# A change to a kernel

A Trainium2 kernel in raw Bass. Each change is traced through the code before it is run; then its result is given, and at the end why.

## The inputs

From the reference program:

~~~python
D_MODEL = 1024
BATCH = 1
SEQ = 512
DEPTH = 1
EPS = 1e-6
D_FF = 2816
MLA_HEADS = 8
QK_NOPE = 64
QK_ROPE = 32
V_DIM = 64
Q_LORA = 384
KV_LORA = 256
ROPE_THETA = 10000.0
DIL_PATTERNS = ((128, 1), (512, 4), (2048, 16))
DIL_GROUPS = len(DIL_PATTERNS)
DIL_HEADS_PER_GROUP = 8
DIL_HEADS = DIL_GROUPS * DIL_HEADS_PER_GROUP
DIL_HEAD_DIM = 64
MAX_DIL = max(r for _, r in DIL_PATTERNS)
NUM_BUCKETS = 32
MAX_DISTANCE = 2048
BLK = 128
MLA_WIDTH = MLA_HEADS * V_DIM
DIL_WIDTH = DIL_HEADS_PER_GROUP * DIL_HEAD_DIM
IN_SIZES = (Q_LORA, KV_LORA, QK_ROPE,
            DIL_HEADS * DIL_HEAD_DIM, DIL_HEADS * DIL_HEAD_DIM, DIL_HEADS * DIL_HEAD_DIM,
            D_MODEL, D_MODEL)
D_IN = int(sum(IN_SIZES))
IN_OFFSETS = tuple(int(v) for v in np.cumsum(IN_SIZES)[:-1])
NEG_INF = -1e30
kernel_name = "hybrid_mla_dilated_gated_macaron"
_drawn_inputs = setup_inputs
def setup_inputs(seed: int = 0) -> dict:
    key = jax.random.key(seed)
    ks = jax.random.split(key, 24)
    def w(k, shape, fan_in):
        return jax.random.normal(k, shape, jnp.float32) * (fan_in ** -0.5)
    def gain(k, shape):
        return 1.0 + 0.02 * jax.random.normal(k, shape, jnp.float32)
    x = jax.random.normal(ks[0], (BATCH, SEQ, D_MODEL), jnp.float32)
    offset = jax.random.randint(ks[1], (BATCH, 1), 0, 4096, dtype=jnp.int32)
    positions = offset + jnp.arange(SEQ, dtype=jnp.int32)[None, :]
    L = DEPTH
    return {
        "x": x,
        "positions": positions,
        "rel_bias": 0.5 * jax.random.normal(ks[2], (NUM_BUCKETS, DIL_HEADS), jnp.float32),
        "norm_final": gain(ks[3], (D_MODEL,)),
        "ffn1_norm": gain(ks[4], (L, D_MODEL)),
        "ffn1_w_gate": w(ks[5], (L, D_MODEL, D_FF), D_MODEL),
        "ffn1_w_up": w(ks[6], (L, D_MODEL, D_FF), D_MODEL),
        "ffn1_w_down": w(ks[7], (L, D_FF, D_MODEL), D_FF),
        "mix_norm": gain(ks[8], (L, D_MODEL)),
        "w_in": w(ks[9], (L, D_MODEL, D_IN), D_MODEL),
        "b_gate": 0.01 * jax.random.normal(ks[10], (L, 2 * D_MODEL), jnp.float32),
        "q_norm": gain(ks[11], (L, Q_LORA)),
        "w_uq": w(ks[12], (L, Q_LORA, MLA_HEADS * (QK_NOPE + QK_ROPE)), Q_LORA),
        "kv_norm": gain(ks[13], (L, KV_LORA)),
        "w_ukv": w(ks[14], (L, KV_LORA, MLA_HEADS * (QK_NOPE + V_DIM)), KV_LORA),
        "w_br_mla": w(ks[15], (L, MLA_WIDTH, D_MODEL), MLA_WIDTH),
        "w_br_dil": w(ks[16], (L, DIL_WIDTH, D_MODEL), DIL_WIDTH),
        "w_out": w(ks[17], (L, D_MODEL, D_MODEL), D_MODEL),
        "ffn2_norm": gain(ks[18], (L, D_MODEL)),
        "ffn2_w_gate": w(ks[19], (L, D_MODEL, D_FF), D_MODEL),
        "ffn2_w_up": w(ks[20], (L, D_MODEL, D_FF), D_MODEL),
        "ffn2_w_down": w(ks[21], (L, D_FF, D_MODEL), D_FF),
    }
def setup_inputs(seed=0):
    import zlib
    import numpy as np
    out = dict(_drawn_inputs(seed))
    spreads = {}
    factors = {'norm_final': 8.997,
     'ffn1_norm': 6.653,
     'mix_norm': 8.0,
     'b_gate': 64.0,
     'q_norm': 8.0,
     'kv_norm': 8.0,
     'ffn2_norm': 20.25}
    for name, (base, spread) in spreads.items():
        noise = np.random.default_rng([zlib.crc32(name.encode()), seed]).standard_normal(out[name].shape)
        drawn = base * np.exp(spread * noise) if base else spread * noise
        out[name] = __import__('jax').numpy.asarray(drawn.astype(out[name].dtype))
    for name, factor in factors.items():
        out[name] = (out[name] * factor).astype(out[name].dtype)
    return out
~~~

## The kernel

This version passes the check below. Parts that the changes do not touch are left out, as marked.

~~~python
import math
from contextlib import ExitStack
import concourse.bass as bass
import numpy as np
from concourse import mybir
F32 = mybir.dt.float32
F32R = mybir.dt.float32r
I32 = mybir.dt.int32
ALU = mybir.AluOpType
ACT = mybir.ActivationFunctionType
AX = mybir.AxisListType
P = 128
SEQ = 512
BLOCKS = SEQ // P
D_MODEL = 1024
KM = D_MODEL // P
D_FF = 2816
KF = D_FF // P
EPS = 1e-6
MLA_HEADS, QK_NOPE, QK_ROPE, V_DIM = 8, 64, 32, 64
QK_DIM = QK_NOPE + QK_ROPE
Q_LORA, KV_LORA = 384, 256
KQ, KKV = Q_LORA // P, KV_LORA // P
ROPE_THETA = 10000.0
GROUPS, GROUP_HEADS, HEAD_DIM = 3, 8, 64
PAIRS = GROUP_HEADS // 2
DIL_QKV = GROUPS * GROUP_HEADS * HEAD_DIM
NUM_BUCKETS, MAX_DISTANCE = 32, 2048
STRIDES = (1, 4, 16)
NEG_INF = -1e30
MLA_SCALE = QK_DIM ** -0.5
DIL_SCALE = HEAD_DIM ** -0.5
def _few_bits(value, bits, parts):
    out = []
    for _ in range(parts - 1):
        unit = 2.0 ** (math.floor(math.log2(value)) + 1 - bits)
        out.append(math.floor(value / unit) * unit)
        value -= out[-1]
    return out + [value]
TWO_PI = _few_bits(2 * math.pi, 9, 4)
IN_KV = Q_LORA
IN_ROPE = IN_KV + KV_LORA
IN_Q = IN_ROPE + QK_ROPE
IN_K = IN_Q + DIL_QKV
IN_V = IN_K + DIL_QKV
IN_GATES = IN_V + DIL_QKV
TILES = 8
HALF = TILES // 2
RAW, SPLIT = 4, 2
DOWN_PARTS = ((0, 8), (8, 15), (15, 22))
LORA_TILES = KQ + KKV
UP_BANKS = 4
UP_SAFE = 4
PIECES = {}
CHUNKS = {}
def _lay_out_stream():
    n = c = 0
    for name, pieces, chunks in (
# ... lines 59 to 66 left out
def first_chunk(h):
    return CHUNKS["mla"] + max(3 * h, 1)
def gate_chunk(h):
    return CHUNKS["mla"] + 3 * h + 5
LATENTS = (KQ, KQ + 1, None, 0, 1, 2)
LATENT_COUNT = (0, 1, None, 2, 3, 4)
C_IDENT, C_ONES, C_EXPAND, C_FOLD = 0, P, 2 * P, 2 * P + SEQ
C_MOD = C_FOLD + SEQ
C_DIV = C_MOD + BLOCKS
C_CAUSAL = C_DIV + BLOCKS
C_FREQ = C_CAUSAL + P
C_TURN, C_PHASE, C_SIGN, C_EPS = C_FREQ + 1, C_FREQ + 2, C_FREQ + 3, C_FREQ + 4
C_END = C_FREQ + 5
G_FFN1, G_MIX, G_FFN2, G_FINAL, G_Q, G_KV = 0, KM, 2 * KM, 3 * KM, 4 * KM, 4 * KM + KQ
G_BIAS = G_KV + KKV
G_END = G_BIAS + 2 * KM
# ... lines 83 to 85 left out
def t5_bucket(distance):
    exact = NUM_BUCKETS // 2
    d = np.maximum(distance, 1).astype(np.float32)
    scaled = np.log(d / np.float32(exact)) / np.float32(math.log(MAX_DISTANCE / exact))
    large = exact + (scaled * np.float32(NUM_BUCKETS - exact)).astype(np.int32)
    return np.where(distance < exact, distance, np.minimum(large, NUM_BUCKETS - 1))
# ... lines 92 to 121 left out
def decoder_layer(nc, x_t, positions, rel_bias, gains_in, tables, onehot_in, mask_in, ffn, w_latent, w_lora_up,
# ... lines 123 to 125 left out
    def sb(name, shape, dt=F32):
        return ctx.enter_context(nc.sbuf_tensor(name, shape, dt))
    def shared(name, shape, dt=F32):
        manager = nc.sbuf_tensor(name, shape, dt)
        held.append(manager)
        return manager.__enter__()
    def give_back(n):
        for _ in range(n):
            held.pop().__exit__(None, None, None)
    def sem(name):
        return ctx.enter_context(nc.semaphore(name))
    with ctx:
        x = sb("x", [P, KM, SEQ])
        act_hi = sb("act_hi", [P, KM, SEQ], F32R)
        act_lo = sb("act_lo", [P, KM, SEQ], F32R)
# ... lines 141 to 144 left out
        gains = sb("gains", [P, G_END])
        half_bias = sb("half_bias", [P, 2 * KM])
        rstd = sb("rstd", [P, SEQ])
        sumsq = sb("sumsq", [P, SEQ])
        square = sb("square", [P, SEQ])
        work = sb("work", [P, 4, SEQ])
# ... lines 151 to 168 left out
        t5_row = shared("t5_row", [GROUP_HEADS, T5_END])
# ... lines 170 to 201 left out
        bank = [ctx.enter_context(nc.psum_tensor(f"bank{i}", [P, SEQ], F32)) for i in range(8)]
        raw_loaded = [sem(f"raw_loaded{i}") for i in range(RAW)]
        hi_ready, lo_ready = sem("hi_ready"), sem("lo_ready")
        piece_done = sem("piece_done")
        inner_done, chunk_taken = sem("inner_done"), sem("chunk_taken")
        x_loaded = [sem(f"x_loaded{k}") for k in range(KM)]
        gains_loaded, scalars_loaded = sem("gains_loaded"), sem("scalars_loaded")
        position_loaded = sem("position_loaded")
        const_loaded, table_loaded = sem("const_loaded"), sem("table_loaded")
        act_rounded, act_split = sem("act_rounded"), sem("act_split")
        squared, sumsq_added = sem("squared"), sem("sumsq_added")
        norm_full, root_ready, rstd_ready = sem("norm_full"), sem("root_ready"), sem("rstd_ready")
        silu_ready, hid_rounded, hid_split = sem("silu_ready"), sem("hid_rounded"), sem("hid_split")
        setup_dve, setup_act, setup_pe = sem("setup_dve"), sem("setup_act"), sem("setup_pe")
        skew_stored, bias_loaded = sem("skew_stored"), sem("bias_loaded")
        own = sem("own")
        gate_ready = sem("gate_ready")
        head_ready, mask_ready = sem("head_ready"), sem("mask_ready")
        mla_scores, mla_max, mla_exp, mla_scaled = sem("mla_scores"), sem("mla_max"), sem("mla_exp"), sem("mla_scaled")
        turned, turned_taken, pv_done = sem("turned"), sem("turned_taken"), sem("pv_done")
# ... lines 222 to 228 left out
        y_ready, stored = sem("y_ready"), sem("stored")
        def load(sp, s, d, source, tiles):
            if s >= RAW:
                sp.wait_ge(lo_ready, s + d - (RAW - 1))
            sp.dma_start(raw[:, s % RAW, 0:tiles * P], source).then_inc(raw_loaded[s % RAW], 16)
        def split_hi(act, s, d, tiles):
            act.wait_ge(raw_loaded[s % RAW], 16 * (s // RAW + 1) + 16 // RAW * d)
            if s >= SPLIT:
                act.wait_ge(piece_done, s + d - (SPLIT - 1))
            nc.scalar.activation(w_hi[:, s % SPLIT, 0:tiles * P], raw[:, s % RAW, 0:tiles * P],
                                 ACT.Copy).then_inc(hi_ready, 1)
        def split_lo(dve, s, d, tiles):
            dve.wait_ge(hi_ready, s + d + 1)
            nc.vector.tensor_tensor(w_lo[:, s % SPLIT, 0:tiles * P], raw[:, s % RAW, 0:tiles * P],
                                    w_hi[:, s % SPLIT, 0:tiles * P].bitcast(F32),
                                    ALU.subtract).then_inc(lo_ready, 1)
        def multiply(s, tiles, out, hi, lo, start=True, stop=True, before=None):
            last = None
            for k, t in enumerate(tiles):
                if before is not None:
                    before(k)
                a = w_hi[:, s % SPLIT, t * P:(t + 1) * P]
                b = w_lo[:, s % SPLIT, t * P:(t + 1) * P]
                first, end = start and k == 0, stop and k == len(tiles) - 1
                nc.tensor.matmul(out, a, hi(k), start=first, stop=False)
                nc.tensor.matmul(out, a, lo(k), start=False, stop=False)
                last = nc.tensor.matmul(out, b, hi(k), start=False, stop=end)
            return last
        def free_chunk(pe, c, banks=2):
            pe.wait_ge(chunk_taken, c + 1 - banks)
        block = ctx.enter_context(nc.Block())
        @block.sync
        def _(sp):
            def load_up_turn(f, turn, i):
                for q in range(4):
                    source = ffn[f][q % 2][bass.ds(2 * (turn + i) + q // 2, 1)]
                    load(sp, PIECES[f"up{f + 1}"] + 4 * turn + q, 4 * i, source.rearrange("a p n -> p (a n)"), TILES)
            def load_down(f):
                with sp.Fori(0, KM // 4) as i:
                    for m in range(4):
                        row = ffn[f][2][bass.ds(4 * i + m, 1)].rearrange("a p n -> p (a n)")
                        for part, (a, b) in enumerate(DOWN_PARTS):
                            load(sp, PIECES[f"down{f + 1}"] + 3 * m + part, 12 * i, row[:, a * P:b * P], b - a)
            def load_ffn(f):
                load_up_turn(f, 0, 0)
                with sp.Fori(0, KF // 2 - 1) as i:
                    load_up_turn(f, 1, i)
                load_down(f)
            load_ffn(0)
            for q in range(6):
                load(sp, PIECES["latent"] + q, 0, w_latent[q], TILES)
            s = PIECES["mla"]
            load(sp, s, 0, w_mla_gates[0], TILES)
            load(sp, s + 1, 0, w_lora_up[0], LORA_TILES)
            with sp.Fori(0, PAIRS - 1) as i:
                for h in range(2):
                    up, gate = (w[bass.ds(2 * i + h + 1, 1)].rearrange("a p n -> p (a n)") for w in (w_lora_up, w_mla_gates))
                    load(sp, s + 2 + 2 * h, 4 * i, up, LORA_TILES)
                    load(sp, s + 3 + 2 * h, 4 * i, gate, TILES)
            load(sp, s + 2 * MLA_HEADS - 2, 0, w_lora_up[MLA_HEADS - 1], LORA_TILES)
            load(sp, s + 2 * MLA_HEADS - 1, 0, w_mla_gates[MLA_HEADS - 1], TILES)
            with sp.Fori(0, PAIRS) as i:
                for q in range(10):
                    load(sp, PIECES["dil"] + q, 12 * i, w_dil[bass.ds(i, 1), q].rearrange("a p n -> p (a n)"), TILES)
                last_gate = w_dil[bass.ds(i, 1), 10].rearrange("a p n -> p (a n)")
                for part in range(2):
                    load(sp, PIECES["dil"] + 10 + part, 12 * i, last_gate[:, part * HALF * P:(part + 1) * HALF * P], HALF)
            for phase, source in (("merge", w_branches), ("out", w_out)):
                with sp.Fori(0, KM // 4) as i:
                    for q in range(4):
                        load(sp, PIECES[phase] + q, 4 * i, source[bass.ds(4 * i + q, 1)].rearrange("a p n -> p (a n)"), TILES)
            load_ffn(1)
            for k in range(KM):
                sp.wait_ge(y_ready, k + 1)
                sp.dma_start(y_t[k], x[:, k, :]).then_inc(stored, 16)
            sp.wait_ge(stored, 16 * KM)
        @block.gpsimd
        def _(pool):
            pool.dma_start(position_i[QK_NOPE:P, :], positions.to_broadcast([P - QK_NOPE, SEQ])).then_inc(position_loaded, 16)
            pool.dma_start(const[:, 0:C_FREQ], tables[:, 0:C_FREQ]).then_inc(const_loaded, 16)
            pool.dma_start(t5_onehot[:, :], onehot_in).then_inc(table_loaded, 16)
            pool.dma_start(t5_mask[:, :], mask_in).then_inc(table_loaded, 16)
            pool.dma_start(t5_rel[:, :], rel_bias).then_inc(table_loaded, 16)
            pool.wait_ge(setup_dve, 1)
            copies = skew.rearrange("h (p n) -> h p n", p=P)[:, :, 0:T5_END]
            row = t5_row[:, :].rearrange("h (a n) -> h a n", a=1).to_broadcast([GROUP_HEADS, P, T5_END])
            pool.dma_start(copies, row).then_inc(skew_stored, 16)
            pool.wait_ge(skew_stored, 16)
            pool.wait_ge(mixed_taken, PAIRS)
            for g, width in enumerate((2 * P, P, P)):
                source = bass.AP(skew.tensor, T5_AT[g] + P - 1,
                                 [[T5_END, P], [P * (T5_END + 1), GROUP_HEADS], [1, width]])
                table = bias0[:, :, :] if g == 0 else bias12[:, g - 1, :, :]
                pool.dma_start(table, source).then_inc(bias_loaded, 16)
        @block.tensor
        def _(pe):
            def norm(k, source, out):
                pe.wait_ge(const_loaded, 16)
                pe.wait_ge(sumsq_added, k)
                nc.tensor.matmul(out, ones, source, start=True, stop=True).then_inc(norm_full, 1)
            def up_turn(f, turn, i, first=False):
                for q in range(4):
                    s = PIECES[f"up{f + 1}"] + 4 * turn + q
                    c = CHUNKS[f"up{f + 1}"] + 4 * turn + q
                    if c >= UP_BANKS:
                        free_chunk(pe, c + 4 * i, UP_BANKS)
                    pe.wait_ge(lo_ready, s + 4 * i + 1)
                    def act_chunk(k):
                        pe.wait_ge(act_split, (0, 2 * KM + KQ + KKV)[f] + k + 1)
                    multiply(s, range(TILES), bank[c % UP_BANKS][:, :], lambda k: act_hi[:, k, :],
                             lambda k: act_lo[:, k, :], before=act_chunk if first and q == 0 else None).then_inc(piece_done, 1)
                    if first and q == 0:
                        norm((KM, 3 * KM + KQ + KKV)[f], sumsq[:, :], bank[7][:, :])
                    if first and f == 0 and q == 1:
                        pe.wait_ge(table_loaded, 48)
                        for g in range(GROUPS):
                            last = nc.tensor.matmul(bank[4 + g][0:GROUP_HEADS, 0:T5_LEN[g]],
                                                    t5_rel[:, g * GROUP_HEADS:(g + 1) * GROUP_HEADS],
                                                    t5_onehot[:, T5_AT[g]:T5_AT[g] + T5_LEN[g]], start=True, stop=True)
                        last.then_inc(setup_pe, 1)
            def down_turn(f, turn, i):
                for m in range(4):
                    c = CHUNKS[f"down{f + 1}"] + 4 * turn + m
                    free_chunk(pe, c + 4 * i)
                    for part, (a, b) in enumerate(DOWN_PARTS):
                        s = PIECES[f"down{f + 1}"] + 12 * turn + 3 * m + part
                        pe.wait_ge(lo_ready, s + 12 * i + 1)
                        pe.wait_ge(hid_split, KF * f + b)
                        multiply(s, range(b - a), bank[c % 2][:, :], lambda k: hid_hi[:, a + k, :],
                                 lambda k: hid_lo[:, a + k, :], start=part == 0, stop=part == 2).then_inc(piece_done, 1)
            def ffn_products(f):
                up_turn(f, 0, 0, first=True)
                with pe.Fori(0, KF // 2 - 1) as i:
                    up_turn(f, 1, i)
                with pe.Fori(0, 2) as i:
                    down_turn(f, 0, i)
            def project(s, d, c, bank_of, before=None):
                free_chunk(pe, c)
                pe.wait_ge(lo_ready, s + d + 1)
                multiply(s, range(TILES), bank_of, lambda k: act_hi[:, k, :], lambda k: act_lo[:, k, :],
                         before=before).then_inc(piece_done, 1)
            ffn_products(0)
            for q in range(6):
                c = CHUNKS["latent"] + q
                project(PIECES["latent"] + q, 0, c, bank[c % 2][:, :],
                        (lambda k: pe.wait_ge(act_split, KM + k + 1)) if q == 0 else None)
                if q == 0:
                    norm(2 * KM, sumsq[:, :], bank[7][:, :])
                if q == 2:
                    norm(2 * KM + KKV, sumsq_kv[:, :], bank[4][:, :])
            def lora(s, d, h, i):
                pe.wait_ge(lo_ready, s + d + 1)
                c = first_chunk(h)
                for part, tiles in enumerate((range(KQ, LORA_TILES), range(KQ))):
                    free_chunk(pe, c + part + 6 * i)
                    base = tiles[0]
                    multiply(s, tiles, bank[(c + part) % 2][:, :], lambda k: lat_hi[:, base + k, :],
                             lambda k: lat_lo[:, base + k, :]).then_inc(piece_done if part else inner_done, 1)
            def turn_values(h, i):
                unit = 4 * h
                for b in range(BLOCKS):
                    last = nc.tensor.transpose(bank[5 + unit % 2][:, b * V_DIM:(b + 1) * V_DIM],
                                               mla_vt[QK_NOPE:P, b * P:(b + 1) * P], ident[QK_NOPE:P, QK_NOPE:P])
                last.then_inc(turned, 1)
# ... lines 393 to 429 left out
                def turn_early(k):
                    if k == 6:
                        turn_probs(h, i, 0)
                        turn_probs(h, i, 1)
# ... lines 434 to 453 left out
            def tokens(g, b):
                return slice(b * P, (b + 1) * P) if g == 0 else slice(b, SEQ, BLOCKS)
# ... lines 456 to 471 left out
            def turn_dil_values(g, i):
                if g:
                    pe.wait_ge(v_taken, g + 3 * i)
                for b in range(BLOCKS):
                    last = nc.tensor.transpose(bank[3][:, b * P:(b + 1) * P], dil_vt[:, g % 2, tokens(g, b)], ident)
                last.then_inc(v_turned, 1)
# ... lines 478 to 507 left out
            with pe.Fori(0, PAIRS) as i:
                s, d, c, e = PIECES["dil"], 12 * i, CHUNKS["dil"], 11 * i
                def dil_project(q):
                    free_chunk(pe, c + e + max(q, 1))
                    pe.wait_ge(lo_ready, s + d + q + 1)
                    multiply(s + q, range(TILES), bank[(c + q) % 2][:, :], lambda k: act_hi[:, k, :],
                             lambda k: act_lo[:, k, :]).then_inc(piece_done, 1)
                def last_gate(part):
                    if part == 0:
                        free_chunk(pe, c + e + 10)
                    pe.wait_ge(lo_ready, s + d + 10 + part + 1)
                    base = part * HALF
                    multiply(s + 10 + part, range(HALF), bank[(c + 10) % 2][:, :], lambda k: act_hi[:, base + k, :],
                             lambda k: act_lo[:, base + k, :], start=part == 0, stop=part == 1).then_inc(piece_done, 1)
                dil_project(0)
                dil_project(1)
# ... lines 524 to 581 left out
            ffn_products(1)
            norm(4 * KM + KQ + KKV, sumsq[:, :], bank[7][:, :])
        @block.scalar
        def _(act):
            act.dma_start(gains[:, :], gains_in).then_inc(gains_loaded, 16)
            act.dma_start(const[:, C_FREQ:C_END], tables[:, C_FREQ:C_END]).then_inc(scalars_loaded, 16)
            for k in range(KM):
                act.dma_start(x[:, k, :], x_t[k]).then_inc(x_loaded[k], 16)
            def round_chunk(k, source, gain, hi):
                if hi is not None:
                    act.wait_ge(gains_loaded, 16)
                    nc.scalar.activation(hi, source, ACT.Copy, scale=gain).then_inc(act_rounded, 1)
                act.wait_ge(gains_loaded, 16)
                if not isinstance(k, int) or k:
                    act.wait_ge(sumsq_added, k)
                nc.scalar.activation(square[:, :], source, ACT.Square).then_inc(squared, 1)
            def root(n, sums, features, out):
                act.wait_ge(scalars_loaded, 16)
                act.wait_ge(norm_full, n + 1)
                nc.scalar.activation(out, sums, ACT.Sqrt, bias=const[:, C_EPS:C_EPS + 1],
                                     scale=1.0 / features).then_inc(root_ready, 1)
            def split_first(q, s, d, step):
                if q != 1:
                    split_hi(act, s + 1, d, TILES)
                if q == 0:
                    split_hi(act, s + 2, d, TILES)
                    step()
            def up_turn(f, turn, i, first=False):
                for q in range(4):
                    s = PIECES[f"up{f + 1}"] + 4 * turn + q
                    c = CHUNKS[f"up{f + 1}"] + 4 * turn + q
                    if first:
                        split_first(q, s, 4 * i, lambda: root((0, 4)[f], bank[7][:, :], D_MODEL, square[:, :]))
                    else:
                        split_hi(act, s + 1, 4 * i, TILES)
                    j = 2 * turn + q // 2
                    act.wait_ge(chunk_taken, c + 4 * i + 1)
                    act.wait_ge(gains_loaded, 16)
                    if q % 2 == 0:
                        nc.scalar.activation(work[:, 1, :], work[:, 0, :], ACT.Silu).then_inc(silu_ready, 1)
                    else:
                        nc.scalar.activation(hid_hi[:, bass.ds(2 * i + j, 1), :],
                                             work[:, 3:4, :], ACT.Copy).then_inc(hid_rounded, 1)
            def down_turn(f, turn, i, gain, final):
                for m in range(4):
                    for part in range(3):
                        s = PIECES[f"down{f + 1}"] + 12 * turn + 3 * m + part
                        if not (final and m == 3 and part == 2):
                            following = DOWN_PARTS[(part + 1) % 3]
                            split_hi(act, s + 1, 12 * i, following[1] - following[0])
                    act.wait_ge(chunk_taken, CHUNKS[f"down{f + 1}"] + 4 * turn + m + 4 * i + 1)
                    k = 4 * turn + m
                    chunk = bass.ds(4 * i + k, 1)
                    before = (KM, 3 * KM + KQ + KKV)[f]
                    if gain is None:
                        round_chunk(4 * i + k + before, x[:, chunk, :], None, None)
                    else:
                        round_chunk(4 * i + k + before, x[:, chunk, :], gains[:, bass.ds(4 * i + k + gain, 1)],
                                    act_hi[:, chunk, :])
            for k in range(KM):
                act.wait_ge(x_loaded[k], 16)
                round_chunk(k, x[:, k, :], gains[:, G_FFN1 + k:G_FFN1 + k + 1], act_hi[:, k, :])
                if k == 0:
                    split_hi(act, 0, 0, TILES)
            nc.scalar.mul(half_bias[:, :], gains[:, G_BIAS:G_BIAS + 2 * KM], 0.5).then_inc(setup_act, 1)
            up_turn(0, 0, 0, first=True)
            with act.Fori(0, KF // 2 - 1) as i:
                up_turn(0, 1, i)
            act.wait_ge(setup_dve, 2)
            nc.scalar.activation(rope[QK_NOPE:P, :], rope[QK_NOPE:P, :], ACT.Sin,
                                 scale=const[QK_NOPE:P, C_SIGN:C_SIGN + 1]).then_inc(setup_act, 1)
            with act.Fori(0, 2) as i:
                down_turn(0, 0, i, G_MIX, False)
            for q in range(6):
                split_first(q, PIECES["latent"] + q, 0, lambda: root(1, bank[7][:, :], D_MODEL, square[:, :]))
# ... lines 657 to 669 left out
            def gate_tanh(c, k):
                act.wait_ge(chunk_taken, c + 1)
                act.wait_ge(setup_act, 1)
                nc.scalar.activation(gates[:, bass.ds(k, 1), :], work[:, 0:1, :], ACT.Tanh,
                                     bias=half_bias[:, bass.ds(k, 1)], scale=0.5).then_inc(gate_ready, 1)
            def take_values(h, i):
                act.wait_ge(turned, 4 * h + 8 * i + 1)
                nc.scalar.copy(mla_v[:, :, :].rearrange("p b n -> p (b n)"),
                               bank[5 + (4 * h) % 2][:, 0:BLOCKS * V_DIM]).then_inc(turned_taken, 1)
            def exponentials(h, i):
                for b, source in enumerate((bank[2][:, 0:P], bank[3][:, 0:2 * P], bank[2][:, P:SEQ], bank[4][:, :])):
                    if b == 0:
                        act.wait_ge(mla_max, h + 2 * i + 1)
                    row = b * (b + 1) // 2
                    nc.scalar.activation(mla_p[:, row * P:(row + b + 1) * P], source, ACT.Exp,
                                         bias=mla_stats[:, 1, b:b + 1], scale=MLA_SCALE,
                                         accum_out=mla_stats[:, 2, b:b + 1]).then_inc(mla_exp, 1)
            def take_probs(h, i):
                for part, width in enumerate((4 * P, 3 * P, 3 * P)):
                    unit = 4 * h + 1 + part
                    act.wait_ge(turned, unit + 8 * i + 1)
                    n = 3 * h + part
                    if n >= 2:
                        act.wait_ge(pv_done, n + 6 * i - 1)
                    nc.scalar.copy(probs_t[:, n % 2, 0:width], bank[5 + unit % 2][:, 0:width]).then_inc(turned_taken, 1)
# ... lines 695 to 723 left out
            def take_dil_values(g, i):
                act.wait_ge(v_turned, g + 3 * i + 1)
                nc.scalar.copy(dil_v[:, g, :, :].rearrange("p b n -> p (b n)"), bank[3][:, :]).then_inc(v_taken, 1)
            def take_dil_probs(unit, i):
                width = 3 * P if unit % 4 == 1 else SEQ
                act.wait_ge(turned, 4 * MLA_HEADS + unit + 8 * i + 1)
                act.wait_ge(pv_done, 3 * MLA_HEADS + unit + 8 * i - 1)
                nc.scalar.copy(probs_t[:, unit % 2, 0:width], bank[5 + unit % 2][:, 0:width]).then_inc(turned_taken, 1)
# ... lines 732 to 750 left out
            for k in range(2 * PAIRS):
                act.wait_ge(mixed_taken, k + 1)
                nc.scalar.copy(act_hi[:, k, :], mixed[:, k, :]).then_inc(mixed_rounded, 1)
            with act.Fori(0, KM // 4) as i:
                for q in range(4):
                    split_hi(act, PIECES["merge"] + q + 1, 4 * i, TILES)
                    act.wait_ge(merge_ready, q + 4 * i + 1)
                    act.wait_ge(gains_loaded, 16)
                    nc.scalar.copy(merged_hi[:, bass.ds(4 * i + q, 1), :], work[:, 2:3, :]).then_inc(merged_rounded, 1)
            for k in range(KM):
                split_hi(act, PIECES["out"] + k + 1, 0, TILES)
# ... lines 762 to 770 left out
        def _(dve):
            count = {"before": 0, "turn": 0, "earlier": 0, "per": 0}
            def one():
                count["turn"] += 1
                return 1
            def so_far():
                return count["before"] + count["turn"] + count["earlier"]
            def enter_loop(i, per):
                count.update(before=count["before"] + count["turn"], turn=0, earlier=i * per, per=per)
            def leave_loop(turns):
                assert count["turn"] == count["per"], count
                count.update(before=count["before"] + turns * count["per"], turn=0, earlier=0)
            def split_chunk(k, source, gain, hi, lo, sums, first):
                if lo is not None:
                    dve.wait_ge(act_rounded, k + 1)
                    nc.vector.scalar_tensor_tensor(out=lo, in0=source, scalar=gain, in1=hi.bitcast(F32),
                                                   op0=ALU.mult, op1=ALU.subtract).then_inc(act_split, 1)
                dve.wait_ge(squared, k + 1)
                if first:
                    nc.vector.tensor_copy(sums, square[:, :]).then_inc(sumsq_added, 1)
                else:
                    dve.wait_ge(sumsq_added, k)
                    nc.vector.tensor_tensor(sums, sums, square[:, :], ALU.add).then_inc(sumsq_added, 1)
            def reciprocal_root(n, root, out):
                dve.wait_ge(root_ready, n + 1)
                nc.vector.reciprocal(out, root).then_inc(rstd_ready, 1)
                dve.wait_ge(rstd_ready, n + 1)
            def split_first(q, s, d, step):
                if q != 1:
                    split_lo(dve, s + 1, d, TILES)
                if q == 0:
                    split_lo(dve, s + 2, d, TILES)
                    step()
            def rotation_angles(q):
                rows = slice(QK_NOPE, P)
                a, n = rope[rows, :], turns[rows, :]
                def less_turns(part):
                    dve.wait_ge(own, so_far())
                    nc.vector.scalar_tensor_tensor(out=a, in0=n, scalar=-part, in1=a, op0=ALU.mult,
                                                   op1=ALU.add).then_inc(own, one())
                if q == 0:
                    dve.wait_ge(position_loaded, 16)
                    dve.wait_ge(scalars_loaded, 16)
                    nc.vector.tensor_copy(n, position_i[rows, :]).then_inc(own, one())
# ... lines 815 to 824 left out
                    for part in TWO_PI:
                        less_turns(part)
                else:
                    dve.wait_ge(own, so_far())
                    nc.vector.tensor_scalar(a, a, const[rows, C_PHASE:C_PHASE + 1], None, ALU.add).then_inc(own, one())
                    dve.wait_ge(own, so_far())
                    nc.vector.tensor_scalar(a, a, 3.1415925, -3.1415925, ALU.min, ALU.max).then_inc(setup_dve, 1)
            def bias_rows():
                dve.wait_ge(setup_pe, 1)
                for g in range(GROUPS):
                    at = slice(T5_AT[g], T5_AT[g] + T5_LEN[g])
                    last = nc.vector.tensor_tensor(t5_row[:, at], bank[4 + g][0:GROUP_HEADS, 0:T5_LEN[g]],
                                                   t5_mask[:, at], ALU.add)
                last.then_inc(setup_dve, 1)
            def up_turn(f, turn, i, first=False):
                for q in range(4):
                    s = PIECES[f"up{f + 1}"] + 4 * turn + q
                    c = CHUNKS[f"up{f + 1}"] + 4 * turn + q
                    j = 2 * turn + q // 2
                    hidden = KF * f + j
                    if first:
                        split_first(q, s, 4 * i, lambda: reciprocal_root((0, 4)[f], square[:, :], rstd[:, :]))
                        if f == 0:
                            rotation_angles(q)
                    else:
                        split_lo(dve, s + 1, 4 * i, TILES)
                    if q % 2 == 0:
                        dve.wait_ge(piece_done, s + 4 * i + 1)
                        nc.vector.tensor_tensor(work[:, 0, :], bank[c % UP_BANKS][:, :], rstd[:, :], ALU.mult).then_inc(chunk_taken, 1)
                    else:
                        dve.wait_ge(silu_ready, hidden + 2 * i + 1)
                        nc.vector.tensor_tensor(work[:, 2, :], work[:, 1, :], rstd[:, :], ALU.mult).then_inc(own, one())
                        dve.wait_ge(piece_done, s + 4 * i + 1)
                        dve.wait_ge(own, so_far())
                        nc.vector.tensor_tensor(work[:, 3, :], bank[c % UP_BANKS][:, :], work[:, 2, :], ALU.mult).then_inc(chunk_taken, 1)
                        chunk = bass.ds(2 * i + j, 1)
                        dve.wait_ge(chunk_taken, CHUNKS[f"up{f + 1}"] + 4 * turn + q + 4 * i + 1)
                        dve.wait_ge(hid_rounded, hidden + 2 * i + 1)
                        nc.vector.tensor_tensor(hid_lo[:, chunk, :], work[:, 3:4, :], hid_hi[:, chunk, :].bitcast(F32),
                                                ALU.subtract).then_inc(hid_split, 1)
                    if first and f == 0 and q == 2:
                        bias_rows()
            def down_turn(f, turn, i, gain, final):
                for m in range(4):
                    for part in range(3):
                        s = PIECES[f"down{f + 1}"] + 12 * turn + 3 * m + part
                        if not (final and m == 3 and part == 2):
                            following = DOWN_PARTS[(part + 1) % 3]
                            split_lo(dve, s + 1, 12 * i, following[1] - following[0])
                    c = CHUNKS[f"down{f + 1}"] + 4 * turn + m
                    k = 4 * turn + m
                    chunk = bass.ds(4 * i + k, 1)
                    dve.wait_ge(piece_done, s + 12 * i + 1)
                    nc.vector.scalar_tensor_tensor(out=x[:, chunk, :], in0=bank[c % 2][:, :].rearrange("p (a n) -> p a n", a=1),
                                                   scalar=0.5, in1=x[:, chunk, :],
                                                   op0=ALU.mult, op1=ALU.add).then_inc(chunk_taken, 1)
                    dve.wait_ge(chunk_taken, c + 4 * i + 1)
                    before = (KM, 3 * KM + KQ + KKV)[f]
                    hi, lo, g = None, None, None
                    if gain is not None:
                        hi, lo, g = act_hi[:, chunk, :], act_lo[:, chunk, :], gains[:, bass.ds(4 * i + k + gain, 1)]
                    split_chunk(4 * i + k + before, x[:, chunk, :], g, hi, lo, sumsq[:, :], False)
            def clear_sums():
                nc.vector.memset(sumsq[:, :], 0.0).then_inc(own, one())
                dve.wait_ge(own, so_far())
            def gate_take(p, parity, before):
                dve.wait_ge(piece_done, p)
                if before is not None:
                    dve.wait_ge(gate_ready, before)
                nc.vector.tensor_tensor(work[:, 0, :], bank[parity][:, :], rstd[:, :], ALU.mult).then_inc(chunk_taken, 1)
            for k in range(KM):
                split_chunk(k, x[:, k, :], gains[:, G_FFN1 + k:G_FFN1 + k + 1], act_hi[:, k, :], act_lo[:, k, :],
                            sumsq[:, :], k == 0)
                if k == 0:
                    split_lo(dve, 0, 0, TILES)
            up_turn(0, 0, 0, first=True)
            with dve.Fori(0, UP_SAFE) as i:
                enter_loop(i, 2)
                up_turn(0, 1, i)
            leave_loop(UP_SAFE)
            dve.wait_ge(skew_stored, 16)
            with dve.Fori(0, KF // 2 - 1 - UP_SAFE) as i:
# ... lines 907 to 912 left out
            for q in range(6):
# ... lines 914 to 925 left out
                else:
                    low, high = slice(QK_NOPE, QK_DIM), slice(QK_DIM, P)
                    nc.vector.tensor_tensor(work[low, 2, :], rope[low, :], rstd[low, :], ALU.mult).then_inc(own, one())
                    nc.vector.tensor_tensor(work[high, 2, :], rope[high, :], rstd[high, :], ALU.mult).then_inc(own, one())
                    dve.wait_ge(own, so_far())
                    nc.vector.tensor_tensor(mla_k[low, 0, :], bank[c % 2][low, :], work[low, 2, :], ALU.mult).then_inc(own, one())
                    nc.vector.tensor_tensor(rotated[low, :], bank[c % 2][high, :], work[high, 2, :], ALU.mult)\
                      .then_inc(chunk_taken, 1)
# ... lines 934 to 942 left out
            def take_query(h, i, parity):
                low, high = slice(QK_NOPE, QK_DIM), slice(QK_DIM, P)
                out = mla_q[:, h % 2, :]
                nc.vector.tensor_tensor(out[0:QK_NOPE, :], bank[parity][0:QK_NOPE, :], rstd_q[0:QK_NOPE, :], ALU.mult)
                nc.vector.tensor_tensor(out[low, :], bank[parity][low, :], rope_q[low, :], ALU.mult)
                if h:
                    dve.wait_ge(head_ready, h + 2 * i)
                nc.vector.tensor_tensor(rotated[low, :], bank[parity][high, :], rope_q[high, :], ALU.mult)\
                  .then_inc(chunk_taken, 1)
            def add_rotated(h, c):
                low = slice(QK_NOPE, QK_DIM)
                dve.wait_ge(chunk_taken, c)
                out = mla_q[low, h % 2, :]
                nc.vector.tensor_tensor(out, out, rotated[low, :], ALU.add).then_inc(head_ready, 1)
            def take_key_value(h, parity):
                nc.vector.tensor_tensor(mla_k[0:QK_NOPE, h % 2, :], bank[parity][0:QK_NOPE, :], rstd_kv[0:QK_NOPE, :], ALU.mult)
                nc.vector.tensor_tensor(mla_vt[QK_NOPE:P, :], bank[parity][QK_NOPE:P, :], rstd_kv[QK_NOPE:P, :], ALU.mult)\
                  .then_inc(chunk_taken, 1)
            def maxima(h, i):
                dve.wait_ge(mla_scores, h + 2 * i + 1)
                for b, source in enumerate((bank[2][:, 0:P], bank[3][:, 0:2 * P], bank[2][:, P:SEQ], bank[4][:, :])):
                    last = nc.vector.tensor_reduce(mla_stats[:, 0, b:b + 1], source, AX.X, ALU.max)
                last.then_inc(own, one())
                dve.wait_ge(own, so_far())
                nc.vector.tensor_scalar(mla_stats[:, 1, :], mla_stats[:, 0, :], -MLA_SCALE, None, ALU.mult).then_inc(mla_max, 1)
            def normalize(h, i):
                dve.wait_ge(mla_exp, 4 * h + 8 * i + 4)
                nc.vector.reciprocal(mla_stats[:, 3, :], mla_stats[:, 2, :]).then_inc(own, one())
                dve.wait_ge(own, so_far())
                for b in range(BLOCKS):
                    row = b * (b + 1) // 2
                    p = mla_p[:, row * P:(row + b + 1) * P]
                    nc.vector.tensor_scalar(p, p, mla_stats[:, 3, b:b + 1], None, ALU.mult).then_inc(mla_scaled, 1)
            def take_mixed(k, units, source):
                dve.wait_ge(pv_done, units)
                nc.vector.tensor_copy(mixed[:, bass.ds(k, 1), :], source.rearrange("p (a n) -> p a n", a=1)).then_inc(mixed_taken, 1)
            def take_lora(s, d, h, i, between=None):
                c = first_chunk(h)
                dve.wait_ge(inner_done, h + 2 * i + 1)
                take_key_value(h, c % 2)
                if between is not None:
                    between()
                dve.wait_ge(piece_done, s + d + 1)
                take_query(h, i, (c + 1) % 2)
                add_rotated(h, c + 6 * i + 2)
# ... lines 988 to 1017 left out
                    def biased(out, source, bias):
                        return nc.vector.scalar_tensor_tensor(out=out, in0=source, scalar=DIL_SCALE, in1=bias,
                                                              op0=ALU.mult, op1=ALU.add)
# ... lines 1021 to 1043 left out
            def take_projection(out, s, d, parity):
                dve.wait_ge(piece_done, s + d + 1)
                nc.vector.tensor_tensor(out, bank[parity][:, :], rstd[:, :], ALU.mult).then_inc(chunk_taken, 1)
# ... lines 1047 to 1087 left out
            def scale_probs(e):
                for g, order, b, blocks, first, width in ((0, 0, 0, 1, 0, P), (0, 0, 1, 3, P, 2 * P),
                                                          (1, 1, 0, 4, 7 * P, P), (2, 1, 0, 4, 11 * P, P)):
                    view = dil_p[:, e, first:first + blocks * width].rearrange("p (b n) -> p b n", b=blocks)
                    at = 8 * order + 2 * b + e
                    by = weight[:, g, at:at + 2 * blocks - 1:2].rearrange("p (b n) -> p b n", n=1)
                    nc.vector.tensor_tensor(view, view, by.to_broadcast([P, blocks, width]), ALU.mult).then_inc(dil_scaled, 1)
# ... lines 1095 to 1164 left out
def _tiles(w):
    k, n = w.shape
    return w.reshape(k // P, P, n // P, P).transpose(2, 1, 0, 3).reshape(n // P, P, k)
def _swapped(w):
    half = QK_ROPE // 2
    return np.concatenate([w, w[:, half:], w[:, :half]], axis=1)
def kernel(**inputs):
# ... lines 1172 to 1175 left out
    def put(name, a):
        arrays[name] = np.ascontiguousarray(a)
# ... lines 1178 to 1195 left out
        def heads(start, g):
            at = start + (g * GROUP_HEADS + 2 * pair) * HEAD_DIM
            return _tiles(w_in[:, at:at + 2 * HEAD_DIM])
# ... lines 1199 to 1211 left out
    a = {n: nc.dram_tensor("in_" + n, v.shape, mybir.dt.from_np(v.dtype), kind="ExternalInput").ap() for n, v in arrays.items()}
    skew = nc.dram_tensor("skew", (GROUP_HEADS, P * (T5_END + 1)), F32, kind="Internal").ap()
    y_t = nc.dram_tensor("y_t", (KM, P, SEQ), F32, kind="ExternalOutput").ap()
    ffn = [[a[f"{f}_{w}"] for w in ("gate", "up", "down")] for f in ("ffn1", "ffn2")]
# ... lines 1216 to 1221 left out
~~~

## The check

Each version is built for the chip and then run in the instruction-level simulator with its race detector on. The run must end, and the outputs must be finite and agree with the reference within bounds. A version can fail by a data race, a semaphore race, a deadlock, NaN or inf, wrong values, a read of memory that it has not written, or a refusal by the build. The simulator fills memory that was never written with NaN and refuses most reads of bytes that still belong to an earlier tile.

## Change 1, to the kernel above

~~~diff
--- before.py
+++ after.py
@@ -49,6 +49,7 @@
 RAW, SPLIT = 4, 2
 DOWN_PARTS = ((0, 8), (8, 15), (15, 22))
 LORA_TILES = KQ + KKV
+WARM_UP = 6
 UP_BANKS = 4
 UP_SAFE = 4
 PIECES = {}
@@ -206,13 +207,14 @@
         inner_done, chunk_taken = sem("inner_done"), sem("chunk_taken")
         x_loaded = [sem(f"x_loaded{k}") for k in range(KM)]
         gains_loaded, scalars_loaded = sem("gains_loaded"), sem("scalars_loaded")
-        position_loaded = sem("position_loaded")
+        zeros_ready, position_loaded = sem("zeros_ready"), sem("position_loaded")
         const_loaded, table_loaded = sem("const_loaded"), sem("table_loaded")
         act_rounded, act_split = sem("act_rounded"), sem("act_split")
         squared, sumsq_added = sem("squared"), sem("sumsq_added")
         norm_full, root_ready, rstd_ready = sem("norm_full"), sem("root_ready"), sem("rstd_ready")
         silu_ready, hid_rounded, hid_split = sem("silu_ready"), sem("hid_rounded"), sem("hid_split")
-        setup_dve, setup_act, setup_pe = sem("setup_dve"), sem("setup_act"), sem("setup_pe")
+        angle_ready, rows_ready = sem("angle_ready"), sem("rows_ready")
+        setup_act, setup_pe = sem("setup_act"), sem("setup_pe")
         skew_stored, bias_loaded = sem("skew_stored"), sem("bias_loaded")
         own = sem("own")
         gate_ready = sem("gate_ready")
@@ -261,6 +263,8 @@
         def _(sp):
             def load_up_turn(f, turn, i):
                 for q in range(4):
+                    if f == 0 and turn == 0 and q == 0:
+                        continue
                     source = ffn[f][q % 2][bass.ds(2 * (turn + i) + q // 2, 1)]
                     load(sp, PIECES[f"up{f + 1}"] + 4 * turn + q, 4 * i, source.rearrange("a p n -> p (a n)"), TILES)
             def load_down(f):
@@ -274,6 +278,10 @@
                 with sp.Fori(0, KF // 2 - 1) as i:
                     load_up_turn(f, 1, i)
                 load_down(f)
+            for k in range(KM):
+                sp.dma_start(x[:, k, :], x_t[k]).then_inc(x_loaded[k], 16)
+                if k == 0:
+                    load(sp, 0, 0, ffn[0][0][0], TILES)
             load_ffn(0)
             for q in range(6):
                 load(sp, PIECES["latent"] + q, 0, w_latent[q], TILES)
@@ -309,7 +317,7 @@
             pool.dma_start(t5_onehot[:, :], onehot_in).then_inc(table_loaded, 16)
             pool.dma_start(t5_mask[:, :], mask_in).then_inc(table_loaded, 16)
             pool.dma_start(t5_rel[:, :], rel_bias).then_inc(table_loaded, 16)
-            pool.wait_ge(setup_dve, 1)
+            pool.wait_ge(rows_ready, 1)
             copies = skew.rearrange("h (p n) -> h p n", p=P)[:, :, 0:T5_END]
             row = t5_row[:, :].rearrange("h (a n) -> h a n", a=1).to_broadcast([GROUP_HEADS, P, T5_END])
             pool.dma_start(copies, row).then_inc(skew_stored, 16)
@@ -337,9 +345,9 @@
                         pe.wait_ge(act_split, (0, 2 * KM + KQ + KKV)[f] + k + 1)
                     multiply(s, range(TILES), bank[c % UP_BANKS][:, :], lambda k: act_hi[:, k, :],
                              lambda k: act_lo[:, k, :], before=act_chunk if first and q == 0 else None).then_inc(piece_done, 1)
-                    if first and q == 0:
+                    if first and q == (1, 0)[f]:
                         norm((KM, 3 * KM + KQ + KKV)[f], sumsq[:, :], bank[7][:, :])
-                    if first and f == 0 and q == 1:
+                    if first and f == 0 and q == 2:
                         pe.wait_ge(table_loaded, 48)
                         for g in range(GROUPS):
                             last = nc.tensor.matmul(bank[4 + g][0:GROUP_HEADS, 0:T5_LEN[g]],
@@ -367,6 +375,9 @@
                 pe.wait_ge(lo_ready, s + d + 1)
                 multiply(s, range(TILES), bank_of, lambda k: act_hi[:, k, :], lambda k: act_lo[:, k, :],
                          before=before).then_inc(piece_done, 1)
+            pe.wait_ge(zeros_ready, 1)
+            for _ in range(WARM_UP):
+                nc.tensor.matmul(bank[7][:, :], work[:, 0, 0:P], work[:, 0, :], start=True, stop=True)
             ffn_products(0)
             for q in range(6):
                 c = CHUNKS["latent"] + q
@@ -585,12 +596,12 @@
         def _(act):
             act.dma_start(gains[:, :], gains_in).then_inc(gains_loaded, 16)
             act.dma_start(const[:, C_FREQ:C_END], tables[:, C_FREQ:C_END]).then_inc(scalars_loaded, 16)
-            for k in range(KM):
-                act.dma_start(x[:, k, :], x_t[k]).then_inc(x_loaded[k], 16)
+            def round_scaled(source, gain, hi):
+                act.wait_ge(gains_loaded, 16)
+                nc.scalar.activation(hi, source, ACT.Copy, scale=gain).then_inc(act_rounded, 1)
             def round_chunk(k, source, gain, hi):
                 if hi is not None:
-                    act.wait_ge(gains_loaded, 16)
-                    nc.scalar.activation(hi, source, ACT.Copy, scale=gain).then_inc(act_rounded, 1)
+                    round_scaled(source, gain, hi)
                 act.wait_ge(gains_loaded, 16)
                 if not isinstance(k, int) or k:
                     act.wait_ge(sumsq_added, k)
@@ -601,7 +612,7 @@
                 nc.scalar.activation(out, sums, ACT.Sqrt, bias=const[:, C_EPS:C_EPS + 1],
                                      scale=1.0 / features).then_inc(root_ready, 1)
             def split_first(q, s, d, step):
-                if q != 1:
+                if q != 1 and s:
                     split_hi(act, s + 1, d, TILES)
                 if q == 0:
                     split_hi(act, s + 2, d, TILES)
@@ -640,14 +651,17 @@
                                     act_hi[:, chunk, :])
             for k in range(KM):
                 act.wait_ge(x_loaded[k], 16)
-                round_chunk(k, x[:, k, :], gains[:, G_FFN1 + k:G_FFN1 + k + 1], act_hi[:, k, :])
+                round_scaled(x[:, k, :], gains[:, G_FFN1 + k:G_FFN1 + k + 1], act_hi[:, k, :])
                 if k == 0:
                     split_hi(act, 0, 0, TILES)
+            split_hi(act, 1, 0, TILES)
+            for k in range(KM):
+                round_chunk(k, x[:, k, :], None, None)
             nc.scalar.mul(half_bias[:, :], gains[:, G_BIAS:G_BIAS + 2 * KM], 0.5).then_inc(setup_act, 1)
             up_turn(0, 0, 0, first=True)
             with act.Fori(0, KF // 2 - 1) as i:
                 up_turn(0, 1, i)
-            act.wait_ge(setup_dve, 2)
+            act.wait_ge(angle_ready, 1)
             nc.scalar.activation(rope[QK_NOPE:P, :], rope[QK_NOPE:P, :], ACT.Sin,
                                  scale=const[QK_NOPE:P, C_SIGN:C_SIGN + 1]).then_inc(setup_act, 1)
             with act.Fori(0, 2) as i:
@@ -780,11 +794,13 @@
             def leave_loop(turns):
                 assert count["turn"] == count["per"], count
                 count.update(before=count["before"] + turns * count["per"], turn=0, earlier=0)
+            def split_scaled(k, source, gain, hi, lo):
+                dve.wait_ge(act_rounded, k + 1)
+                nc.vector.scalar_tensor_tensor(out=lo, in0=source, scalar=gain, in1=hi.bitcast(F32),
+                                               op0=ALU.mult, op1=ALU.subtract).then_inc(act_split, 1)
             def split_chunk(k, source, gain, hi, lo, sums, first):
                 if lo is not None:
-                    dve.wait_ge(act_rounded, k + 1)
-                    nc.vector.scalar_tensor_tensor(out=lo, in0=source, scalar=gain, in1=hi.bitcast(F32),
-                                                   op0=ALU.mult, op1=ALU.subtract).then_inc(act_split, 1)
+                    split_scaled(k, source, gain, hi, lo)
                 dve.wait_ge(squared, k + 1)
                 if first:
                     nc.vector.tensor_copy(sums, square[:, :]).then_inc(sumsq_added, 1)
@@ -796,7 +812,7 @@
                 nc.vector.reciprocal(out, root).then_inc(rstd_ready, 1)
                 dve.wait_ge(rstd_ready, n + 1)
             def split_first(q, s, d, step):
-                if q != 1:
+                if q != 1 and s:
                     split_lo(dve, s + 1, d, TILES)
                 if q == 0:
                     split_lo(dve, s + 2, d, TILES)
@@ -828,14 +844,14 @@
                     dve.wait_ge(own, so_far())
                     nc.vector.tensor_scalar(a, a, const[rows, C_PHASE:C_PHASE + 1], None, ALU.add).then_inc(own, one())
                     dve.wait_ge(own, so_far())
-                    nc.vector.tensor_scalar(a, a, 3.1415925, -3.1415925, ALU.min, ALU.max).then_inc(setup_dve, 1)
+                    nc.vector.tensor_scalar(a, a, 3.1415925, -3.1415925, ALU.min, ALU.max).then_inc(angle_ready, 1)
             def bias_rows():
                 dve.wait_ge(setup_pe, 1)
                 for g in range(GROUPS):
                     at = slice(T5_AT[g], T5_AT[g] + T5_LEN[g])
                     last = nc.vector.tensor_tensor(t5_row[:, at], bank[4 + g][0:GROUP_HEADS, 0:T5_LEN[g]],
                                                    t5_mask[:, at], ALU.add)
-                last.then_inc(setup_dve, 1)
+                last.then_inc(rows_ready, 1)
             def up_turn(f, turn, i, first=False):
                 for q in range(4):
                     s = PIECES[f"up{f + 1}"] + 4 * turn + q
@@ -862,7 +878,7 @@
                         dve.wait_ge(hid_rounded, hidden + 2 * i + 1)
                         nc.vector.tensor_tensor(hid_lo[:, chunk, :], work[:, 3:4, :], hid_hi[:, chunk, :].bitcast(F32),
                                                 ALU.subtract).then_inc(hid_split, 1)
-                    if first and f == 0 and q == 2:
+                    if first and f == 0 and q == 3:
                         bias_rows()
             def down_turn(f, turn, i, gain, final):
                 for m in range(4):
@@ -892,11 +908,14 @@
                 if before is not None:
                     dve.wait_ge(gate_ready, before)
                 nc.vector.tensor_tensor(work[:, 0, :], bank[parity][:, :], rstd[:, :], ALU.mult).then_inc(chunk_taken, 1)
+            nc.vector.memset(work[:, 0, :], 0.0).then_inc(zeros_ready, 1)
             for k in range(KM):
-                split_chunk(k, x[:, k, :], gains[:, G_FFN1 + k:G_FFN1 + k + 1], act_hi[:, k, :], act_lo[:, k, :],
-                            sumsq[:, :], k == 0)
+                split_scaled(k, x[:, k, :], gains[:, G_FFN1 + k:G_FFN1 + k + 1], act_hi[:, k, :], act_lo[:, k, :])
                 if k == 0:
                     split_lo(dve, 0, 0, TILES)
+            split_lo(dve, 1, 0, TILES)
+            for k in range(KM):
+                split_chunk(k, x[:, k, :], None, None, None, sumsq[:, :], k == 0)
             up_turn(0, 0, 0, first=True)
             with dve.Fori(0, UP_SAFE) as i:
                 enter_loop(i, 2)
~~~

### Trace

**Step 1: the diff in order.**
- `WARM_UP = 6` is added.
- Semaphores: `zeros_ready`, `angle_ready` and `rows_ready` come in; `setup_dve` goes.
- Sync: the loads of `x[:, k, :]` (8 of them) move here, with piece 0 after k=0. `load_up_turn` skips f=0, turn=0, q=0.
- GpSimd: the wait on `setup_dve` 1 becomes `rows_ready` 1.
- Tensor: the first `norm` moves to q=1 for f=0 (bank 7). The t5 matmuls move to q=2 (banks 4 to 6). Six matmuls on `work[:, 0, :]` into bank 7 are added at the front.
- Scalar: the x DMAs are removed, `round_scaled` is factored out, `split_first` gains `and s`, the squares move to a second loop after `split_hi(act, 1, 0, TILES)`, and Sin waits for `angle_ready` 1.
- Vector: `split_scaled` is factored out, `split_first` gets the same condition, the clamp increments `angle_ready`, `bias_rows` increments `rows_ready` and runs after q=3, a memset of `work[:, 0, :]` is added, and the sums move to a second loop after `split_lo(dve, 1, 0, TILES)`.

**Step 2: is piece 0 loaded exactly once, with the right shape?** Sync issues x0, then `load(sp, 0, 0, ffn[0][0][0], TILES)`, then x1 to x7, then `load_ffn(0)`. The old source was `bass.ds(0, 1)` rearranged "a p n -> p (a n)", so element [0] has the same [P, 1024] layout. The destination is `raw[:, 0, 0:1024]`, and `raw_loaded[0]` reaches 16. Pieces 1, 2 and 3 come from q=1..3 without waits. Piece 4 waits for `lo_ready` 1. The skip needs `turn == 0`; the loop uses turn 1, so no later piece is lost. Closed.

**Step 3: who orders x for its readers?** Scalar does `act.wait_ge(x_loaded[k], 16)`, the full count of a DMA, before `round_scaled`. Vector reads x in `split_scaled` only after `dve.wait_ge(act_rounded, k + 1)`, which scalar raises on completion of an instruction issued after that wait. The later squares are on scalar, which has already made all eight waits. The issuing queue changed, yet each chunk keeps its own semaphore. The gains wait sits in `round_scaled`. Closed.

**Step 4: the warm-up operands.** The memset writes all of `work[:, 0, :]`, 128 x 512 float32, and increments `zeros_ready`. TensorE waits for 1, then uses 128 stationary and 512 moving columns. Output is 512 fp32 in one bank, the limit the Trainium skill's PSUM page gives. Each has `start=True`, and nobody reads the result. The next write to bank 7 is `norm`, also `start=True`, on the same engine, in issue order.

Could vector overwrite `work[:, 0, :]` while a warm-up matmul reads it? The first overwrite is in `up_turn` q=0, after `dve.wait_ge(piece_done, s + 4 * i + 1)` with value 1. That increment is on a matmul issued after the warm-ups, and the skill's TensorE page states that matmuls start and end in program order. The same wait orders memset against overwrite on vector. `piece_done` closes both.

**Step 5: the piece counts around `split_first`.** The passing code began with split 0 at the first chunk, and its q=0 call split 1 then 2. Now split 1 is explicit. With s=0 at q=0, `q != 1 and s` is false, so only piece 2 is split. q=1: none. q=2: s=2, piece 3. q=3: piece 4. Each once. Both engines carry the same order 0, 1, 2, 3, 4, so `hi_ready` and `lo_ready` match their `s + d + 1`. The latents and f=1 begin at a nonzero s, so their calls are unchanged. The body of `_lay_out_stream` is left out; `split_hi(act, 0, 0, TILES)` and the old `s + 1` at q=0 agree with up1 starting at 0.

Slots: piece 1 uses w slot 1 for the first time. Piece 2 uses slot 0 and scalar waits `piece_done` 1; vector's slot-0 write waits `hi_ready` 3, which follows that.

**Step 6: is there a cycle at the start?**
- Scalar: round 0, split 0, rounds 1 to 7, split 1. These need loads only.
- Vector: memset, lo 0, piece 0 split, seven more, then piece 1 split with `hi_ready` 2. These need scalar's items above only.
- Tensor: warm-ups, then piece 0 with `act_split` 1..8 and `lo_ready` 1; then piece 1 with `lo_ready` 2; then `norm` with `sumsq_added` 8.
- Scalar square k waits `sumsq_added` k; vector sum k waits `squared` k+1. k=0 is a copy with no predecessor. k=4: square waits 4, sum waits `squared` 5 and `sumsq_added` 4. k=7 ends at 8.
- Scalar then: `split_hi` 2 with `piece_done` 1, and root with `norm_full` 1. Vector: lo 2 with `hi_ready` 3, then `root_ready` 1.

The moved norm sits behind piece 1, which needs `lo_ready` 2; that is produced before the squares. Nothing in this chain waits on `rstd`. No cycle.

**Step 7: the shared scratch `square`.** Root writes `square[:, :]` after `norm_full` 1, which follows `sumsq_added` 8, so all vector reads have ended. Square k overwrites k-1 only after `sumsq_added` k. Vector's reciprocal reads it after `root_ready`. Closed.

**Step 8: first turn, q=1 to 3.** q=1: vector waits `silu_ready` 1, `piece_done` 2, takes bank 1. q=2: scalar splits piece 3 after `piece_done` 2; tensor runs piece 2, then `table_loaded` 48 and the t5 matmuls, raising `setup_pe`. q=3: tensor waits `lo_ready` 4, already independent of vector's rows. Scalar splits piece 4 after `piece_done` 3 and `raw_loaded[0]` 32; that load waited only for `lo_ready` 1. Vector finishes q=3 and then enters `bias_rows`, waiting `setup_pe` 1, which tensor raised before piece 3. It proceeds. Tensor's next turn waits `lo_ready` 5 and `chunk_taken` 1. No cycle.

Bank collision? Up chunks use banks 0 to 3 and norm bank 7; t5 uses 4, 5 and 6, read by vector only after `setup_pe`. Banks 4 to 6 are not written again before the latent phase, whose first product waits for `act_split` values vector raises in `down_turn`, after the rows. Closed.

**Step 9: t5 buffers that share space.** Does the later `bias_rows` collide with hidden chunks? Vector writes chunks 0 and 1 before it, 2 to 9 in the `UP_SAFE` loop, and waits `skew_stored` 16 before chunk 10 and on. The old code already wrote 2 to 9 with the row DMA possibly in flight, and chunk 0 before the rows were read. Chunk 1 is new before the rows, but it lies among the chunks that may be written before `skew_stored`; the old schedule let it land before the skew DMA read `t5_row`, and also while the tables were loading into later uses only.

Correction on that last clause: the table reads by TensorE precede `setup_pe`. In the old code that was after q=1, before vector's chunk 1 at q=3. Now they follow piece 2. Vector's chunk 1 write waits `piece_done` 4, and piece 3 is issued after the t5 matmuls, so the operands are already read. `t5_mask` is read by vector after chunk 1; its layout is left out, and the printed `UP_SAFE` boundary treats low chunks as outside the shared area. No printed line shows an overlap.

**Step 10: the split of `setup_dve`.** Old order: rows gave 1, clamp gave 2. New order: clamp, then rows. GpSimd waits `rows_ready` 1, raised by the last of three vector operations, as before. Scalar's Sin waits `angle_ready` 1, raised by the final clamp, itself behind `own` waits. One increment each, so no ambiguous wait. The middle of `rotation_angles` is left out. The memset uses `zeros_ready`, so `own` and the loop assertion of 2 per turn are undisturbed.

**Step 11: totals for later phases.** The first phase still gives `act_rounded` 8, `act_split` 8, `squared` 8, `sumsq_added` 8, `norm_full` 1 and `setup_act` 1, because the second loops pass `None` for hi and lo. `down_turn` starting at `KM` fits. For f=1 `(1, 0)[f]` keeps q=0.

**Step 12: forecast.** No fault was found. The riskiest new access is the warm-up's read of `work[:, 0, :]`, closed by `zeros_ready` on one side and `piece_done` 1 on the other. The remaining doubt lies in the unseen placement of `t5_mask` and `t5_row`. The version should pass.

Verdict before the run: it passes the check (chance of passing: 91 in 100).

### Result

The version passed the check.

## Why change 1 passed

A near version failed with a data race:

~~~text
RaceCondition: Single-core race (core 0)
WRITE(t5_row) without proper synchronization with prior op READ(t5_row) that updates skew_stored to 16, but this WRITE only waited on skew_stored >= 0. The prior op is SDMA packets on SWDGE queue 0 (qPoolDynamic) engines 0,1,2,3,4,5,6,7 (#5 on engine 0).
Prior Instruction I-667 :  PL DMACopy wait:S[setup_dve]>=1 out=[dt.float32@skew_set:[[894, 1024], [1, 1], [1, 893]]] in=[dt.float32@t5_row_set:[[893, 8], [0, 128], [1, 893]]] queue=qPoolDynamic mode=Copy oob_is_err=True cce_op=AluOpType.bypass single_packet=False ant_dge_precooked=False  update:S[skew_stored]+=16
[cut]
~~~

From that version to this one:

~~~diff
--- before.py
+++ after.py
@@ -214,5 +214,6 @@
         norm_full, root_ready, rstd_ready = sem("norm_full"), sem("root_ready"), sem("rstd_ready")
         silu_ready, hid_rounded, hid_split = sem("silu_ready"), sem("hid_rounded"), sem("hid_split")
-        setup_dve, setup_act, setup_pe = sem("setup_dve"), sem("setup_act"), sem("setup_pe")
+        angle_ready, rows_ready = sem("angle_ready"), sem("rows_ready")
+        setup_act, setup_pe = sem("setup_act"), sem("setup_pe")
         skew_stored, bias_loaded = sem("skew_stored"), sem("bias_loaded")
         own = sem("own")
@@ -317,5 +318,5 @@
             pool.dma_start(t5_mask[:, :], mask_in).then_inc(table_loaded, 16)
             pool.dma_start(t5_rel[:, :], rel_bias).then_inc(table_loaded, 16)
-            pool.wait_ge(setup_dve, 1)
+            pool.wait_ge(rows_ready, 1)
             copies = skew.rearrange("h (p n) -> h p n", p=P)[:, :, 0:T5_END]
             row = t5_row[:, :].rearrange("h (a n) -> h a n", a=1).to_broadcast([GROUP_HEADS, P, T5_END])
@@ -661,5 +662,5 @@
             with act.Fori(0, KF // 2 - 1) as i:
                 up_turn(0, 1, i)
-            act.wait_ge(setup_dve, 2)
+            act.wait_ge(angle_ready, 1)
             nc.scalar.activation(rope[QK_NOPE:P, :], rope[QK_NOPE:P, :], ACT.Sin,
                                  scale=const[QK_NOPE:P, C_SIGN:C_SIGN + 1]).then_inc(setup_act, 1)
@@ -844,5 +845,5 @@
                     nc.vector.tensor_scalar(a, a, const[rows, C_PHASE:C_PHASE + 1], None, ALU.add).then_inc(own, one())
                     dve.wait_ge(own, so_far())
-                    nc.vector.tensor_scalar(a, a, 3.1415925, -3.1415925, ALU.min, ALU.max).then_inc(setup_dve, 1)
+                    nc.vector.tensor_scalar(a, a, 3.1415925, -3.1415925, ALU.min, ALU.max).then_inc(angle_ready, 1)
             def bias_rows():
                 dve.wait_ge(setup_pe, 1)
@@ -851,5 +852,5 @@
                     last = nc.vector.tensor_tensor(t5_row[:, at], bank[4 + g][0:GROUP_HEADS, 0:T5_LEN[g]],
                                                    t5_mask[:, at], ALU.add)
-                last.then_inc(setup_dve, 1)
+                last.then_inc(rows_ready, 1)
             def up_turn(f, turn, i, first=False):
                 for q in range(4):
~~~

The easiest place to break was the store of `t5_row` to `skew`. The change runs `bias_rows()` at q=3, after `rotation_angles(q)` in the same turn, so the clamp now completes ahead of the rows. Two different vector results had shared one semaphore.

In the near version both `tensor_scalar(a, a, 3.1415925, ...)` and the last row addition incremented `setup_dve`, and GpSimd waited for 1. The clamp's increment alone meets that wait. The row DMA, I-667 with `wait:S[setup_dve]>=1`, may then read `t5_row` before the additions write it. The message names exactly that pair of accesses: a WRITE of `t5_row` that waited only on `skew_stored >= 0`, against the DMA's earlier READ.

In the kernel before the change, `bias_rows()` ran at q=2, and by the trace's reading the rows gave 1 and the clamp 2. That order is likely what protected the wait, since part of `rotation_angles` is left out.

Here `last.then_inc(rows_ready, 1)` and `pool.wait_ge(rows_ready, 1)` tie the DMA to the rows alone, and the clamp raises `angle_ready`. The rule comes from the message and the code: a wait orders an access only if the increment that meets it follows that access. The written instruction's id is cut.

The trace in hindsight. The forecast was right. Step 10 decided it: it records that the order turned to clamp, then rows, and that each new semaphore has one increment. It did not spell out that a shared count would let the DMA run early, and step 12 ranked the warm-up read as riskiest instead. Recounted: `piece_done` 1 for piece 2, `raw_loaded[0]` 32 for piece 4, `lo_ready` 1 for its load, chunks 2 to 9 in the `UP_SAFE` loop. Step 9 rested on the left-out layout of `t5_mask` and `t5_row`; step 5 partly on `_lay_out_stream`; step 10 on unseen lines of `rotation_angles`. The pass settles those doubts for the simulator only; the chip was not run.

To carry over. When a change reorders two producers that increment one semaphore, check for each waiter which increment now meets its count, above all a DMA that waits for the first.
